# A change to a kernel

A Trainium2 kernel in raw Bass. Each change is traced through the code before it is run; then its result is given, and at the end why.

## The inputs

From the reference program:

~~~python
D_MODEL = 1024
BATCH = 1
SEQ = 512
DEPTH = 1
D_MIX = D_MODEL
DIFF_WIDTH = D_MIX // 2
DIFF_HEADS = 4
DIFF_QK_DIM = 64
DIFF_V_DIM = DIFF_WIDTH // DIFF_HEADS
NSA_WIDTH = D_MIX - DIFF_WIDTH
NSA_HEADS = 8
NSA_HEAD_DIM = NSA_WIDTH // NSA_HEADS
NSA_KV_HEADS = 2
NSA_GROUP = NSA_HEADS // NSA_KV_HEADS
CMP_BLOCK = 32
CMP_STRIDE = 16
CMP_HIDDEN = 256
SEL_BLOCK = 64
SEL_TOPK = 8
N_LOCAL_BLOCKS = 2
FORCE_BONUS = 1000.0
WINDOW = 512
Q_BLOCK = 128
SEL_Q_BLOCK = 32
RMS_EPS = 1e-6
NEG_BIG = -1e30
COL_DIFF_Q = DIFF_HEADS * 2 * DIFF_QK_DIM
COL_DIFF_K = DIFF_HEADS * 2 * DIFF_QK_DIM
COL_DIFF_V = DIFF_WIDTH
COL_DIFF_Z = DIFF_WIDTH
COL_NSA_Q = NSA_WIDTH
COL_NSA_KV = 6 * NSA_KV_HEADS * NSA_HEAD_DIM
COL_NSA_Z = NSA_WIDTH
COL_NSA_GATE = 3 * NSA_HEADS
IN_COLS = COL_DIFF_Q + COL_DIFF_K + COL_DIFF_V + COL_DIFF_Z + COL_NSA_Q + COL_NSA_KV + COL_NSA_Z + COL_NSA_GATE
D_CONV = 512
CONV_K = 3
N_HEADS = 8
HEAD_DIM = 64
D_ATTN = N_HEADS * HEAD_DIM
N_IDX_HEADS = 8
def setup_inputs(seed=0):
    out = dict(first_inputs(seed))
    for name, value in second_inputs(seed + 1).items():
        if name != "x":
            out[name + "_2"] = value
    return out
def setup_inputs(seed=0):
    import zlib
    import numpy as np
    out = dict(_drawn_inputs(seed))
    spreads = {}
    factors = {'norm_g': 2.673,
     'diff_q_norm_g': 4.71,
     'diff_k_norm_g': 5.756,
     'diff_lambda_q1': 34.09,
     'diff_lambda_k2': 3.112,
     'diff_subln_g': 4.824,
     'nsa_q_norm_g': 8.0,
     'nsa_k_norm_g': 8.0,
     'cmp_pos': 3.667,
     'cmp_b1': 8.0,
     'g_mix_2': 2.696,
     'b_gate_2': 8.0,
     'g_ffn_2': 11.792,
     'g_final_2': 7.745,
     'rel_bias_2': 3.434}
    for name, (base, spread) in spreads.items():
        noise = np.random.default_rng([zlib.crc32(name.encode()), seed]).standard_normal(out[name].shape)
        drawn = base * np.exp(spread * noise) if base else spread * noise
        out[name] = __import__('jax').numpy.asarray(drawn.astype(out[name].dtype))
    for name, factor in factors.items():
        out[name] = (out[name] * factor).astype(out[name].dtype)
    return out
~~~

## The kernel

This version passes the check below. Parts that the changes do not touch are left out, as marked.

~~~python
import math
from collections import Counter
from contextlib import ExitStack
import concourse.bass as bass
import numpy as np
from concourse import mybir
P = 128
T = 512
D = 1024
NT = T // P
ND = D // P
DH = 64
DIFF_HEADS = 4
NSA_HEADS = 8
# ... lines 15 to 17 left out
NCMP = (T - CMP_BLOCK) // CMP_STRIDE + 1
# ... lines 19 to 26 left out
LRING = 7
# ... lines 28 to 31 left out
EPS = 1e-6
# ... lines 33 to 40 left out
R_GDQ, R_GDK, R_GNQ, R_GKC, R_GKS, R_GKW, R_GSUB = 88, 89, 90, 91, 92, 93, 94
NROWS = 95
N_SMALL = 2
K_IDENT, K_ONES, K_MASK, K_CMASK, K_CVALID, K_STEP, K_END = 0, 128, 256, 768, 896, 1024, 1032
def shape_constants():
# ... lines 46 to 49 left out
    ones = np.kron(np.eye(2), np.ones((DH, DH)) / DH)
    c = np.arange(32)[None, None, :]
    t = np.arange(P)[:, None, None] + P * np.arange(NT)[None, :, None]
# ... lines 53 to 59 stand in the diff
    n = np.arange(BIASW) - (P - 1)
    large = MAX_EXACT + np.floor(np.log(np.maximum(n, 1) / MAX_EXACT) / math.log(MAX_DISTANCE / MAX_EXACT)
                                 * (BUCKETS - MAX_EXACT) + 1e-9).astype(np.int64)
    bucket = np.where(n < MAX_EXACT, n, np.minimum(large, BUCKETS - 1))
    onehot = ((np.arange(BUCKETS)[:, None] == bucket[None, :]) & ((n >= 0) & (n < T))[None, :]).astype(np.float32)
    return const, distance, onehot
class Tile:
    def __init__(self, c0, m, kind, idx):
        self.c0, self.m, self.kind, self.idx = c0, m, kind, idx
# ... lines 69 to 75 left out
        self.g, self.new, self.done = parts[0][0], [], []
# ... lines 77 to 81 left out
def build(nc, a, out):
# ... lines 83 to 90 left out
    def token_units(name, w, c0, kind, half, ktiles=ND, act=False):
# ... lines 92 to 135 left out
    left = {b: [] for b in range(8)}
# ... lines 137 to 140 left out
    def upto(name, n=1):
        count[name] += n
        return count[name]
# ... lines 144 to 146 left out
        waits, left[b] = left[b], None
        assert waits is not None
        return b, waits
    def later(delay, do):
        pending.append((slot_now[0] + delay, do))
# ... lines 152 to 184 left out
        t.ax_waits = ax_left.get(t.ax, [])
    NORM, AUX_COPY = ("dq", "dk", "nq", "kd"), ("viw",)
    AUXB = [(2, 3)]
# ... lines 188 to 196 stand in the diff
            t.x_in = upto("aux_in")
            left[t.bank] = [("aux_in", t.x_in)]
        elif t.kind in ("cmp", "kik"):
            t.ve = upto("ve_evac")
            left[t.bank] = [("ve_evac", t.ve)]
        elif t.kind in ("z", "nz"):
            t.norms, t.auxes = count["norm_done"], count["aux_done"]
            t.ve = upto("ve_evac")
            t.sc = upto("sc_evac")
            t.z = upto("z_done")
            left[t.bank] = [("ve_evac", t.ve)]
            later(1, lambda: emit("z_finish", t=t))
        elif t.kind == "hidden":
            t.hid = upto("hid_done", 2)
            left[6] = left[7] = [("hid_done", t.hid)]
        elif t.kind == "residual":
            t.res = upto("res_done")
            left[t.bank] = [("res_done", t.res)]
            emit("evacuate", t=t)
            emit("row", nth=norms_so_far[0], half=t.idx[0], i=t.idx[1], res=t.res)
            return
        elif t.kind in ("branch_a", "branch_b"):
            t.branch = upto("branch_done")
            left[t.bank] = [("branch_done", t.branch)]
        else:
            t.sc = upto("sc_evac")
            left[t.bank] = [("sc_evac", t.sc)]
        emit("evacuate", t=t)
# ... lines 225 to 229 left out
        left[t.aux_bank] = [("aux_copied", t.copied)]
        emit("aux", t=t)
    def sums(pair):
        banks = [take(AUXB[0]) for _ in pair]
        done = upto("aux_done")
        for t in pair:
            t.aux, t.root = done, upto("aux_root")
        for b, _ in banks:
            left[b] = [("aux_root", pair[1].root)]
        emit("sums", pair=pair, banks=[b for b, _ in banks], waits=[w for _, waits in banks for w in waits])
        later(1, lambda: emit("roots", pair=pair, banks=[b for b, _ in banks]))
    def finish(t):
        if t.kind in NORM:
            t.recip = upto("recip_done")
            t.normed = upto("norm_done")
            ax_left[t.ax] = [("norm_done", t.normed)]
        emit("finish", t=t)
    def follow(u):
        group = [t for t in u.tiles if t.kind in NORM + AUX_COPY]
# ... lines 249 to 262 stand in the diff
            return
        high_at, low_at = ((0, 1, 2, 3), (2, 3, 4, 5)) if size == 2 else ((0, 0, 1, 1), (1, 2, 3, 3))
        if nxt is nz_u[0]:
            low_at = (1, 2, 4, 5)
        for n, o in enumerate(range(0, ND * 256, PIECE)):
            if high_at[n]:
                later(high_at[n], lambda o=o: emit("high_piece", u=nxt, o=o))
# ... lines 270 to 273 left out
    def project(us, banks, size, before=None):
        for u in us:
            started = False
            for j, t in enumerate(u.tiles):
                if u.first:
                    t.bank, t.waits = take(banks)
# ... lines 280 to 287 left out
                    t.done = upto("tile_done") if end and u.last else None
# ... lines 289 to 325 left out
            t.done = upto("tile_done")
# ... lines 327 to 389 left out
    def small_arrays():
        first_pieces[0] += 1
        if first_pieces[0] != 2:
            return
        left[7], left[6] = [("rows_done", 1)], [("rows_done", 2)]
        emit("small_arrays")
    RING4, RING2 = (0, 1, 2, 3), (0, 1)
    AUXB[0] = (4, 5)
    def hidden(kv):
        t = Tile(0, P, "hidden", kv)
        t.bank, t.waits = 6, left[6] + left[7]
        left[6] = left[7] = None
        for half in range(2):
# ... lines 403 to 405 left out
        def turn_hidden():
            emit("turn_hidden", t=t)
            evacuated(t)
        later(1, turn_hidden)
    head_units = order[:2]
    head_tiles = head_units[0].tiles + head_units[1].tiles
    for t in head_tiles:
        t.bank, t.waits = take(RING4)
        t.done = upto("tile_done")
    for k in range(ND):
        h_hi_at[R_NORM, k] = ("h_hi_done", upto("h_hi_done"))
        h_lo_at[R_NORM, k] = ("h_lo_done", upto("h_lo_done"))
# ... lines 418 to 432 stand in the diff
    project(dk_u[:1], RING4, 4, small_arrays)
    hidden(0)
    key_waits, value_waits = [], []
    def first_keys():
        key_waits.extend(left[7])
        left[7] = [("kc_done", 1)]
        emit("keys", part=0)
    later(2, first_keys)
    later(3, lambda: emit("keys", part=1))
    later(4, lambda: emit("keys", part=2))
# ... lines 443 to 446 left out
        left[6] = [("kc_squares", 2)]
        emit("values")
    def scores(b):
        waits = left[6] + left[7]
        left[6] = left[7] = [("cmp_lg_done", b + 1)]
        emit("cmp", b=b, part=0, waits=waits)
        for part in range(1, 3):
            later(part, lambda part=part: emit("cmp", b=b, part=part, waits=None))
# ... lines 455 to 464 left out
    left[4], left[5], left[6] = None, None, None
    left[3] = left[7] = [("diff_evac", len(jobs["diff"]))]
    AUXB[0] = (2,)
    turn[RING2] = 0
    def ahead(which, steps, start=0):
        done = [0]
# ... lines 471 to 492 left out
    last_of_block = count["tile_done"]
    def heads_out(h):
        t = Tile(0, P, "heads", h)
        t.bank, t.waits = take(RING2)
        t.done = upto("tile_done")
        t.ve = upto("mix_done")
        left[t.bank] = [("mix_done", t.ve)]
# ... lines 500 to 524 left out
    left[4] = left[5] = pt_at[last.t:last.t + 2]
    left[3] = left[6] = pt_at[nsa_last[2].t:nsa_last[2].t + 2]
    left[2] = left[7] = [("o_out", NSA_HEADS // 2)]
# ... lines 528 to 537 left out
    left[4] = left[5] = left[6] = left[7] = None
# ... lines 539 to 563 left out
    left[3] = left[6] = pt_at[t_n - 2:t_n]
    left[2] = left[7] = [("o_out", (NSA_HEADS + DSA_HEADS) // 2)]
    left[4] = left[5] = [("lg_done", sub_n)]
    last_gate, last_gate_evac = count["tile_done"], count["sc_evac"]
# ... lines 568 to 580 left out
    ffn_at = dict(tile=count["tile_done"], n=ffn_u[0].n, waits=[left[b] for b in range(4)])
    assert ffn_u[0].n == out2_u[-1].n + 1
    emit("ffn", **ffn_at)
    count["tile_done"] += 4 * FFN_STEPS
    fresh[0] = None
    left[0], left[1] = [("gsilu", NFF - 1)], [("gsilu", NFF)]
    left[2], left[3] = [("act_done", NFF - 1)], [("act_done", NFF)]
    for j, u in enumerate(ffn_u):
        u.used = ("tile_done", ffn_at["tile"] + 2 * j + 2)
# ... lines 590 to 595 left out
    with ctx:
        def sb(name, shape, dt=F32):
            return ctx.enter_context(nc.sbuf_tensor(name, shape, dt))
        def sem(name):
            return ctx.enter_context(nc.semaphore(name))
        const = sb("const", [P, K_END])
        col = sb("col", [P, NROWS])
        relb = sb("relb", [BUCKETS, DSA_HEADS])
        rbc = sb("rbc", [P, T])
# ... lines 605 to 613 left out
        L = sb("L", [P, LRING, T])
        PT = sb("PT", [P, PRING, T])
        st = sb("st", [P, 304])
# ... lines 617 to 635 left out
            return v
        zflat = zs[:, :, :].rearrange("p a b -> p (a b)")
        dq, dk, nq, dv, kd = (region(2048 * j, 4, T) for j in range(5))
# ... lines 639 to 644 stand in the diff
        causal_distance = region(13312, T)
        pc = region(13824, 2, 512)
        cmp_w1 = [[region(4096, NPAIR // 2, CMP_HIDDEN), region(8192, NPAIR // 2, CMP_HIDDEN)],
# ... lines 648 to 653 left out
        def scratch(t):
            return L[0:t.m, t.ax[1], :]
# ... lines 656 to 673 left out
        def causal_window(i):
            return slice(T - P - P * i, T)
# ... lines 676 to 681 left out
        bank = [ctx.enter_context(nc.psum_tensor(f"bank{j}", [P, T], F32)) for j in range(8)]
        S_BANKS, T_BANKS, O_BANKS, DIFF_O, KEY_BANK, VALUE_BANK, CMP_BANKS = (4, 5), (6, 3), (7, 2), (7, 3), 7, 6, (6, 7)
# ... lines 684 to 690 stand in the diff
            o = base + 4 * (job.n % 8)
            return st[:, o:o + 2 * len(job.parts)]
        def stat(base, job, c, p):
            o = 2 * p + c
            return stats(base, job)[:, o:o + 1]
        def diff_coef(job, p):
            o = ST_DC + 2 * (job.n % 8) + p
            return st[:, o:o + 1]
        def columns(job, p):
            return slice(job.offset(p), job.offset(p + 1))
# ... lines 701 to 707 left out
            if t in turned_before:
                return t_end[turned_before[t]]
            return 0 if t in alternate or t < PRING else t_end[t - PRING]
# ... lines 711 to 717 stand in the diff
        hi_done, lo_done, part_done, tile_done = sem("hi_done"), sem("lo_done"), sem("part_done"), sem("tile_done")
        lo_dve = sem("lo_dve")
        sc_evac, ve_evac, res_done, branch_done = sem("sc_evac"), sem("ve_evac"), sem("res_done"), sem("branch_done")
        setup_done, eps_done = sem("setup_done"), sem("eps_done")
        lam_dot, lam_exp, zero_done = sem("lam_dot"), sem("lam_exp"), sem("zero_done")
        squares, base_done, roots, xn_done = sem("squares"), sem("base_done"), sem("roots"), sem("xn_done")
        h_hi_done, h_lo_done = sem("h_hi_done"), sem("h_lo_done")
        aux_in, aux_done, aux_root, aux_copied = sem("aux_in"), sem("aux_done"), sem("aux_root"), sem("aux_copied")
        recip_done, norm_done, kd_done = sem("recip_done"), sem("norm_done"), sem("kd_done")
        dve_step = sem("dve_step")
        s_done, lg_done, ex_done, p_done = sem("s_done"), sem("lg_done"), sem("ex_done"), sem("p_done")
        scale_done, tr_done, pt_done, pv_done = sem("scale_done"), sem("tr_done"), sem("pt_done"), sem("pv_done")
        pt_dve = sem("pt_dve")
        diff_evac, o_out, mix_done = sem("diff_evac"), sem("o_out"), sem("mix_done")
        flat_done, hid_mm, hid_done, kc_mm = sem("flat_done"), sem("hid_mm"), sem("hid_done"), sem("kc_mm")
        hid_copied, hid_turned = sem("hid_copied"), sem("hid_turned")
        kc_squares, kc_avg, kc_root, kc_done = sem("kc_squares"), sem("kc_avg"), sem("kc_root"), sem("kc_done")
        cmp_s_done, cmp_lg_done, cmp_ex_done, cmp_p_done = sem("cmp_s_done"), sem("cmp_lg_done"), sem("cmp_ex_done"), sem("cmp_p_done")
        diff_sums, diff_root, diff_recip, diff_out = sem("diff_sums"), sem("diff_root"), sem("diff_recip"), sem("diff_out")
        table_in, rows_mm = sem("table_in"), sem("rows_mm")
        rows_done, scratch_in, bias_in = sem("rows_done"), sem("scratch_in"), sem("bias_in")
        ix_s, ix_relu, ix_acc, topk_done = sem("ix_s"), sem("ix_relu"), sem("ix_acc"), sem("topk_done")
        conv_done = sem("conv_done")
        gsilu, act_done, a_hi_done, a_lo_done = sem("gsilu"), sem("act_done"), sem("a_hi_done"), sem("a_lo_done")
        ffn_half = sem("ffn_half")
        last_half, last_res = sem("last_half"), sem("last_res")
        gain_done, recip_last, y_act = sem("gain_done"), sem("recip_last"), sem("y_act")
        gfin_in, y_done, out_done = sem("gfin_in"), sem("y_done"), sem("out_done")
        bias_dram = nc.dram_tensor("bias_dram", [DSA_HEADS, BIASW], F32, kind="Internal").ap()
# ... lines 747 to 753 stand in the diff
        def wait_free(engine, waits):
            for name, value in waits:
                engine.wait_ge(by_name[name], value)
# ... lines 757 to 761 left out
        def act_done_at(u, j):
            return j + 1 if u.act0 == 0 else down_u[0].nk + u.act0
        def squares_at(nth, half, i):
# ... lines 765 to 776 stand in the diff
            toks = slice(P * i, P * i + P)
            n = P * (i + 1)
            if job.which == "diff":
                return dq[rows, g, toks], dk[rows, g, 0:n]
            if job.which == "nsa":
                return nq[rows, g, toks], kd[rows, 2 * job.br + (g // 2 != c), 0:n]
            return q2[rows, g, toks], k2[rows, 0:n]
        block = ctx.enter_context(nc.Block())
        @block.sync
        def _(sp):
            def load(u):
                if u.n >= 2:
                    wait_free(sp, [(order[u.n - 2].lo_by, order[u.n - 2].lo_end)])
                for src, c0, width in u.parts:
                    sp.dma_start(slot(raw, u.n, u)[:, :, c0:c0 + width], src).then_inc(raw_in[u.n % 2], 16)
# ... lines 792 to 797 left out
            sp.dma_start(const[:, :], a["const"]).then_inc(const_in, 16)
# ... lines 799 to 832 left out
        def _(pool_e):
# ... lines 834 to 840 left out
            def finish(t):
                if t.kind not in NORM:
                    return
                pool_e.wait_ge(recip_done, t.recip)
                pool_e.wait_ge(ve_evac, t.ve)
                r = scratch(t)
                x = dests[t.kind][:, t.idx, :]
                nc.gpsimd.tensor_tensor(kd[:, 2 * t.idx, :] if t.kind == "kd" else x, x, r, ALU.mult).then_inc(norm_done, 1)
# ... lines 849 to 868 left out
                if kind == "finish" and e["t"] is not nk_u.tiles[1]:
# ... lines 870 to 889 left out
        def _(sc):
            act_fn = nc.scalar.activation
            def head():
                for q in range(ND // 2):
# ... lines 894 to 902 left out
                    for k in (2 * q, 2 * q + 1):
                        if k >= 2:
                            sc.wait_ge(sq_added, max(k - 2, 1))
                        act_fn(square_rows[:, k % 2, :], x_t[:, k, :], ACT.Square).then_inc(sq_done, 1)
                sc.wait_ge(ss_mm, 1)
                act_fn(rbc[:, :], bank[4][:, :], ACT.Sqrt, scale=1.0 / D, bias=eps).then_inc(r_root, 1)
                act_fn(st[:, ST_RS:ST_RS + NT], bank[5][:, 0:2 * NT].rearrange("p (i c) -> p i c", c=2)[:, :, 0], ACT.Sqrt,
                       scale=1.0 / D, bias=eps).then_inc(r_root, 1)
            def split_hi(u, cols):
# ... lines 912 to 916 left out
                act_fn(w_hi[:, u.n % 2, cols], raw[:, u.n % 2, cols], ACT.Copy).then_inc(hi_done, 1)
            def split_act_hi(u):
# ... lines 919 to 922 left out
                for o, k, nk in act_pieces(u):
                    act_fn(h_hi[:, o:o + nk, :], act[:, k:k + nk, :], ACT.Copy).then_inc(a_hi_done, 1)
            def row_scale(i):
                return st[:, ST_RR + i:ST_RR + i + 1]
            def evacuate(t):
# ... lines 928 to 930 left out
                src = bank[t.bank][0:t.m, :]
                if kind == "hidden":
                    sc.wait_ge(hid_turned, t.done)
                    for j in range(2):
                        act_fn(hid[:, idx, j, :], bank[6 + j][:, 0:2 * NCMP], ACT.Silu,
# ... lines 936 to 958 stand in the diff
                    if t.z > 2:
                        sc.wait_ge(z_done, t.z - 2)
                    act_fn(z_tanh[:, t.z % 2, :], mix(idx + (4 if kind == "nz" else 0)), ACT.Tanh, scale=0.5).then_inc(sc_evac, 1)
                    return
                sc.wait_ge(tile_done, t.done)
                if kind in AUX_COPY:
                    wait_free(sc, t.ax_waits)
                    act_fn(scratch(t), src, ACT.Copy).then_inc(aux_in, 1)
# ... lines 967 to 969 left out
                if kind == "dv":
                    if idx[1] == 0:
                        sc.wait_ge(r_done, 2)
                    act_fn(dv[:, idx[1], 0:256], src[:, 0:256], ACT.Copy, scale=row_scale(idx[1])).then_inc(sc_evac, 1)
# ... lines 974 to 977 left out
                if kind == "iq":
                    act_fn(iq[:, idx, :], src, ACT.Copy).then_inc(sc_evac, 1)
                if kind == "q2":
                    act_fn(q2[:, idx, :], src, ACT.Copy, scale=-(DH ** -0.5)).then_inc(sc_evac, 1)
                if kind in ("cb", "cc", "cx"):
                    dst = dict(cb=ya, cc=cc, cx=cx)[kind][:, idx, :]
                    act_fn(dst, src, ACT.Copy).then_inc(sc_evac, 1)
                if kind == "gate":
# ... lines 986 to 989 left out
                    act_fn(gate(idx), src, ACT.Tanh, scale=0.5, bias=col[:, R_BGATE + idx:R_BGATE + idx + 1])\
                        .then_inc(sc_evac, 1)
# ... lines 992 to 999 stand in the diff
                act_fn(x, x, ACT.Copy, scale=st[:, ST_RR + i:ST_RR + i + 1]).then_inc(y_act, 1)
                if i == NT - 1:
                    sc.wait_ge(y_act, NT)
                    sc.dma_start(out[0, T - P:T, 0:LAST_COLS], x).then_inc(out_done, 16)
            def last_rows(half, i, res):
                x, o = xres[:, i, 512 * half:512 * half + 512], (ST_SS2 if half else ST_SS) + i
                base, seen = ST_BASE + i, squares_at(3, half, i)
                if half and i == NT - 1:
# ... lines 1008 to 1011 left out
                    x, base, seen = x[:, 256:512], ST_LAST, seen + 1
                sc.wait_ge(res_done, res)
                act_fn(L[:, 2 + i, 0:x.shape[1]], x, ACT.Square, accum_out=st[:, o:o + 1]).then_inc(squares, 1)
                if half:
                    sc.wait_ge(squares, seen)
                    sc.wait_ge(base_done, 4 if i == NT - 1 else 3)
                    act_fn(st[:, ST_RS + i:ST_RS + i + 1], st[:, o:o + 1], ACT.Sqrt, scale=1.0 / D,
                           bias=st[:, base:base + 1]).then_inc(roots, 1)
                if half and i != NT - 2:
                    scaled(i)
            def row(nth, half, i, res):
# ... lines 1023 to 1031 left out
                if half:
                    sc.wait_ge(squares, squares_at(nth, half, i))
                    sc.wait_ge(base_done, nth)
                    act_fn(st[:, ST_RS + i:ST_RS + i + 1], st[:, o:o + 1], ACT.Sqrt, scale=1.0 / D,
                           bias=st[:, ST_BASE + i:ST_BASE + i + 1]).then_inc(roots, 1)
            def attend(which, k):
                js = jobs[which]
                if which == "diff" and 0 <= k - LAG - 2 < len(js):
                    job = js[k - LAG - 2]
                    sc.wait_ge(pv_done, job.n + 1)
                    for p, (g, i) in enumerate(job.parts):
                        ins = act_fn(oacc[:, i, P * g:P * g + P], bank[DIFF_O[job.n % 2]][:, P * p:P * p + P], ACT.Copy,
                                     scale=stat(ST_C2, job, 0, p))
                    ins.then_inc(diff_evac, 1)
                if 0 <= k - LAG < len(js):
                    job = js[k - LAG]
                    w, rows = job.width, NCMP if job.compressed else P
# ... lines 1049 to 1095 left out
            for kind, e in plan:
# ... lines 1097 to 1111 left out
                if kind == "transpose_norm":
                    for t in e["tiles"]:
                        sc.wait_ge(tile_done, t.done)
                        act_fn(h_hi[:, t.idx, :], bank[t.bank][:, :], ACT.Copy,
                               scale=col[:, e["gain"] + t.idx:e["gain"] + t.idx + 1]).then_inc(h_hi_done, 1)
# ... lines 1117 to 1131 left out
                if kind == "diff_norm" and e["m"] == 0:
                    sc.wait_ge(diff_sums, DIFF_HEADS * NT)
                    act_fn(st[:, ST_DSS + 16:ST_DSS + 32], st[:, ST_DSS:ST_DSS + 16], ACT.Sqrt, scale=1.0 / P,
                           bias=eps).then_inc(diff_root, 1)
# ... lines 1136 to 1145 left out
                if kind == "ffn":
                    n0, t0 = e["n"], e["tile"]
                    def ffn_step(f, first=False):
# ... lines 1149 to 1151 left out
                        for j in range(2):
# ... lines 1153 to 1155 left out
                            act_fn(L[:, j, :], bank[j][:, :], ACT.Silu).then_inc(gsilu, 1)
                        sc.wait_ge(raw_in[n0 % 2], f * 16 + (ffn_u[0].arrived + 16))
                        sc.wait_ge(tile_done, f * 4 + (t0 + 2))
                        act_fn(w_hi[:, n0 % 2, :], raw[:, n0 % 2, :], ACT.Copy).then_inc(hi_done, 1)
# ... lines 1160 to 1164 left out
        def _(ve):
            v = nc.vector
            count_, sums_ = [0], [0]
            def chain(ins):
                ins.then_inc(dve_step, 1)
                count_[0] += 1
                ve.wait_ge(dve_step, count_[0])
            def spread(x, *dims):
                return bass.AP(x.tensor, x.offset, [list(x.ap[0])] + [list(d) for d in dims])
            v.memset(eps, EPS).then_inc(eps_done, 1)
            def head():
                for q in range(ND // 2):
                    for k in (2 * q, 2 * q + 1):
                        ve.wait_ge(h_hi_done, k + 1)
                        v.scalar_tensor_tensor(h_lo[:, k, :], x_t[:, k, :], col[:, R_NORM + k:R_NORM + k + 1],
                                               h_hi[:, k, :].bitcast(F32), ALU.mult, ALU.subtract).then_inc(h_lo_done, 1)
                    for k in (2 * q, 2 * q + 1):
                        if k == 0:
                            continue
                        ve.wait_ge(sq_done, k + 1)
                        if k > 1:
# ... lines 1186 to 1203 stand in the diff
                    v.tensor_tensor_reduce(out=lam_in[:, 2 * j, :], in0=lam_in[:, 2 * j, :], in1=lam_in[:, 2 * j + 1, :],
# ... lines 1205 to 1210 stand in the diff
                chain(v.tensor_scalar(neglam, st[:, ST_LAM:ST_LAM + 1], -LAM_INIT, None, ALU.add))
                ve.wait_ge(rows_mm, 1)
                v.tensor_scalar(bias_row[:, T:BIASW], bank[7][0:DSA_HEADS, 0:BIASW - T], -1.0, None, ALU.mult).then_inc(rows_done, 1)
                ve.wait_ge(rows_mm, 2)
                v.tensor_scalar(bias_row[:, 0:T], bank[6][0:DSA_HEADS, 0:T], -1.0, None, ALU.mult).then_inc(rows_done, 1)
# ... lines 1216 to 1229 stand in the diff
                    if kind == "nz" and idx == 0:
                        ve.wait_ge(norm_done, t.norms)
                        ve.wait_ge(aux_done, t.auxes)
                    v.tensor_tensor(x, src[:, :], rbc[:, :], ALU.mult).then_inc(ve_evac, 1)
                if kind == "residual":
                    half, i = idx
                    x = xres[:, i, 512 * half:512 * half + 512]
                    if t is down_u[-1].tiles[-1]:
                        ve.wait_ge(last_half, 1)
                        v.tensor_tensor(x, src[:, :], x, ALU.add).then_inc(last_res, 1)
                        last_row(NT - 2)
                        ve.wait_ge(tile_done, t.done)
# ... lines 1242 to 1245 left out
                    ve.wait_ge(tile_done, t.done)
                    if t in out1_u[0].tiles:
                        ve.wait_ge(x_in[i], 16)
                    if t in merged_tiles:
                        v.scalar_tensor_tensor(x, src[:, :], 0.5, x, ALU.mult, ALU.add).then_inc(res_done, 1)
                    else:
                        v.tensor_tensor(x, src[:, :], x, ALU.add).then_inc(res_done, 1)
                if kind == "cmp":
                    ve.wait_ge(tile_done, t.done)
# ... lines 1255 to 1282 left out
            def finish(t):
                if t.kind in NORM:
                    ve.wait_ge(aux_root, t.root)
                    r = scratch(t)
                    v.reciprocal(r, r).then_inc(recip_done, 1)
                    if t.kind == "kd":
                        ve.wait_ge(recip_done, t.recip)
                        for kv in range(KVH):
                            rows, from_ = slice(DH * (1 - kv), DH * (1 - kv) + DH), slice(DH * kv, DH * kv + DH)
                            ins = v.tensor_tensor(kd[rows, 2 * t.idx + 1, :], kda[from_, t.idx, :], r[from_, :], ALU.mult)
                        ins.then_inc(kd_done, 1)
                    return
                blocks = bank[t.aux_bank][:, :].rearrange("p (i c) -> p i c", c=P)
                ve.wait_ge(aux_done, t.aux)
                if t.kind == "viw":
                    v.tensor_copy(v2, blocks[:, :, 0:DH])
                    v.tensor_scalar(iw, blocks[:, :, DH:DH + 8], 8 ** -0.5 * DH ** -0.5, None, ALU.mult)\
                        .then_inc(aux_copied, 1)
# ... lines 1301 to 1310 left out
            def logits(job):
                for c in range(2):
# ... lines 1313 to 1317 left out
                    for p, (g, i) in enumerate(job.parts):
                        n = P * (i + 1)
                        x = L[:, r % LRING, columns(job, p)]
                        src, bias = bank[S_BANKS[c]][:, columns(job, p)], causal_distance[:, causal_window(i)]
# ... lines 1322 to 1326 left out
                        else:
                            chain(v.tensor_tensor(x, src, spread(bh[:, 2 * g + c, n - 1:n], [-1, n]), ALU.add))
                            src, bias = x, pm_of(i)
# ... lines 1330 to 1494 left out
            for kind, e in plan:
# ... lines 1496 to 1520 left out
                if kind == "hidden" and e["half"] == 1:
                    ve.wait_ge(hid_mm, e["t"].done)
                    for j in range(2):
                        rows = slice(DH * j, DH * j + 2 * NCMP)
# ... lines 1525 to 1560 left out
                if kind == "index":
                    i, w = 1 + e["m"] // 4, P * (2 + e["m"] // 4)
                    for r in (2 * e["m"], 2 * e["m"] + 1):
                        h = r % DSA_HEADS
                        ve.wait_ge(ix_relu, r + 1)
                        src = L[:, r % 4, 0:w]
# ... lines 1567 to 1599 left out
        def _(pe):
            mm = nc.tensor.matmul
# ... lines 1602 to 1615 left out
            def matmuls(u, t, j, ks, end, part, fresh):
# ... lines 1617 to 1646 left out
                if last:
                    ins.then_inc(tile_done, 1)
                elif part is not None:
                    ins.then_inc(part_done, 1)
            def last_columns(u, t, j, ks):
                hi, lo = slot(w_hi, u.n, u), slot(w_lo, u.n, u)
                cols = slice(P * j, P * j + P)
                for half in range(2):
# ... lines 1655 to 1661 left out
                    ins.then_inc((last_half, tile_done)[half], 1)
            def aux(t):
                pe.wait_ge(aux_in, t.x_in)
                wait_free(pe, t.aux_waits)
                dst = bank[t.aux_bank]
                for i in range(NT):
                    ins = nc.tensor.transpose(dst[:, P * i:P * i + t.m], scratch(t)[:, P * i:P * i + P],
# ... lines 1669 to 1675 stand in the diff
                for n, t in enumerate(pair):
                    for half in range(2):
                        rows = slice(DH * half, DH * half + DH)
                        o = DH * (half ^ n)
                        ins = mm(bank[banks[half]][o:o + DH, :], ones[rows, rows], scratch(t)[rows, :], start=True, stop=True)
                ins.then_inc(aux_done, 1)
# ... lines 1682 to 1797 left out
            def turn_hidden(t):
                pe.wait_ge(hid_copied, t.done)
                for j in range(2):
                    rows = slice(DH * j, DH * j + 2 * NCMP)
                    ins = nc.tensor.transpose(bank[6 + j][:, 0:2 * NCMP], hidden_rows[rows, :], ident[rows, rows])
                ins.then_inc(hid_turned, 1)
            def keys(part):
# ... lines 1805 to 1812 left out
                if part == 1:
                    pe.wait_ge(kc_squares, 1)
                    mm(bank[KEY_BANK][:, P:P + 2 * NCMP], ones, kc[:, :], start=True, stop=True).then_inc(kc_avg, 1)
# ... lines 1816 to 1824 left out
            def cmp_scores(b, waits):
# ... lines 1826 to 1828 left out
                for m in range(2):
                    for i in range(NT):
                        for half in range(2):
                            rows, o = slice(DH * half, DH * half + DH), P * m + 32 * i
                            ins = mm(bank[CMP_BANKS[half]][:, o:o + NCMP], nq[rows, 2 * b + m, P * i:P * i + P],
                                     kc_t[rows, NCMP * b:NCMP * b + NCMP], start=True, stop=True)
                            if m == 1 and i == NT - 1:
                                ins.then_inc(cmp_s_done, 1)
            idle_rows = vc[:, :, :].rearrange("p a b -> p (a b)")
            pe.wait_ge(zero_done, 1)
            for n in range(18):
# ... lines 1840 to 1859 stand in the diff
                            if p == 0:
                                pe.wait_ge(hi_done, 2 * q + j + 1)
# ... lines 1862 to 1864 left out
                        ins = mm(bank[t.bank][:, :], slot(w, j, head_units[j])[:, k, t.c0:t.c0 + P], x[:, k, :],
                                 start=k == 0 and p == 0, stop=k == ND - 1 and p == 2)
                        if k == ND - 1 and p == 2:
                            ins.then_inc(tile_done, 1)
                    if k % 2 and k < ND - 1:
                        ins.then_inc(part_done, 1)
            for kind, e in plan:
# ... lines 1872 to 1928 left out
                if kind == "index":
                    i, w = 1 + e["m"] // 4, P * (2 + e["m"] // 4)
                    for half in range(2):
                        r = 2 * e["m"] + half
                        rows = slice(DH * half, DH * half + DH)
# ... lines 1934 to 1974 left out
def vector_columns(given):
    rows = [given["norm_g"], given["g_mix_2"], given["g_ffn_2"], given["b_gate_2"], given["conv_w_2"], given["cmp_b1"],
            given["cmp_pos"]]
    rows = [x.reshape(-1, P) for x in rows]
# ... lines 1979 to 1993 left out
    ins = {name: nc.dram_tensor(f"in_{name}", x.shape, mybir.dt.from_np(x.dtype), kind="ExternalInput").ap()
           for name, x in arrays.items()}
# ... lines 1996 to 1999 left out
~~~

## The check

Each version is built for the chip and then run in the instruction-level simulator with its race detector on. The run must end, and the outputs must be finite and agree with the reference within bounds. A version can fail by a data race, a semaphore race, a deadlock, NaN or inf, wrong values, a read of memory that it has not written, or a refusal by the build. The simulator fills memory that was never written with NaN and refuses most reads of bytes that still belong to an earlier tile.

## Change 1, to the kernel above

~~~diff
--- before.py
+++ after.py
@@ -53,7 +53,6 @@
     ok = (c * CMP_STRIDE + CMP_BLOCK - 1 <= t) & (c < NCMP)
     steps = [np.where(p < DH, 2.0 ** (2 * g + 1), 2.0 ** (2 * g + 2)) for g in range(NSA_HEADS // 2)]
     steps += [np.full((P, 1), 4.0 ** (h + 1)) for h in range(DIFF_HEADS)]
-    steps = [-(DH ** -0.5) * x for x in steps]
     const = np.concatenate([np.eye(P), ones, mask, np.where(ok, 0.0, BIG).reshape(P, -1),
                             np.where(ok, 1.0, 0.0).reshape(P, -1)] + steps, 1).astype(np.float32)
     distance = np.maximum(dist, 0).astype(np.float32)
@@ -188,9 +187,9 @@
     def evacuated(t):
         if t.kind in NORM:
             ax_slot(t)
+            t.x_in = upto("aux_in")
+            t.eps = upto("eps_added")
             t.ve = upto("ve_evac")
-            t.x_in = upto("aux_in")
-            t.squared = upto("row_squares") if t.kind in ("dk", "kd") else None
             left[t.bank] = [("ve_evac", t.ve)]
         elif t.kind in AUX_COPY:
             ax_slot(t)
@@ -249,14 +248,14 @@
         if not group:
             return
         if group[0].kind in NORM:
-            later(1, lambda: sums(group))
+            later(2, lambda: sums(group))
         else:
             later(1, lambda: [aux(t) for t in group])
         if group[0].kind == "kd":
-            later(3, lambda: finish(group[0]))
-            later(5, lambda: finish(group[1]))
+            later(4, lambda: finish(group[0]))
+            later(6, lambda: finish(group[1]))
             return
-        later(3, lambda: [finish(t) for t in group])
+        later(4 if group[0].kind in NORM else 3, lambda: [finish(t) for t in group])
     def split_ahead(u, nxt, size):
         emit("split", u=nxt, of=u)
         if nxt.hi_n == 1:
@@ -418,15 +417,13 @@
     head_part = [upto("part_done") for _ in range(ND // 2 - 1)]
     for u in head_units:
         u.used = ("tile_done", u.tiles[-1].done)
-    left[4] = left[5] = [("r_root", 2)]
+    left[4] = left[5] = [("r_root", 2), ("setup_done", 2)]
     emit("head")
     emit("split", u=order[2], of=order[1])
     for o in range(0, PIECE * len(head_part), PIECE):
         emit("high_piece", u=order[2], o=o)
-    for t in head_tiles[:2]:
-        evacuated(t)
     emit("high_piece", u=order[2], o=PIECE * len(head_part))
-    for t in head_tiles[2:]:
+    for t in head_tiles:
         evacuated(t)
     for u in head_units:
         follow(u)
@@ -639,6 +636,7 @@
         square_rows, square_sum = region(2048, 2, T), region(3072, T)
         ones_all, lam_in = region(3584, P), region(3712, 4, DH)
         z_tanh = region(15104, 2, T)
+        eps_rows = L[:, 6, :]
         x_t = zs[:, :, :].rearrange("p a b -> p (a b)").rearrange("p (k n) -> p k n", n=T)
         vd = region(10240, 2, NT, P)
         oacc = region(11264, NT, 512)
@@ -684,7 +682,7 @@
         LAST_BANK, LAST_COLS = 4, 384
         ST_MN, ST_SM, ST_RS, ST_EPS, ST_NEGLAM, ST_SS, ST_RR, ST_LAM = 0, 32, 64, 80, 81, 84, 92, 96
         ST_SS2, ST_BASE, ST_LAST = 224, 228, 232
-        ST_CMN, ST_CSM, ST_TOP, ST_DSS, ST_C2, ST_DC = 100, 116, 132, 160, 256, 288
+        ST_CMN, ST_CSM, ST_TOP, ST_DSS, ST_C2, ST_DC, ST_GNQ, ST_GDQ = 100, 116, 132, 160, 256, 288, 216, 220
         eps = st[:, ST_EPS:ST_EPS + 1]
         neglam = st[:, ST_NEGLAM:ST_NEGLAM + 1]
         def stats(base, job):
@@ -711,7 +709,7 @@
         const_in, cols_in = sem("const_in"), sem("cols_in")
         xt_in, head_in = [sem(f"xt_in{k}") for k in range(ND)], [sem(f"head_in{j}") for j in range(ND)]
         sq_done, sq_added, ss_mm, r_root, r_done = sem("sq_done"), sem("sq_added"), sem("ss_mm"), sem("r_root"), sem("r_done")
-        z_done, ones_done, row_squares = sem("z_done"), sem("ones_done"), sem("row_squares")
+        z_done, ones_done, eps_added = sem("z_done"), sem("ones_done"), sem("eps_added")
         small_in, w1_in = sem("small_in"), [sem(f"w1_in{j}") for j in range(4)]
         x_in = [sem(f"x_in{i}") for i in range(NT)]
         raw_in = [sem("raw_in0"), sem("raw_in1")]
@@ -747,7 +745,7 @@
         by_name = dict(hi_done=hi_done, lo_done=lo_done, lo_dve=lo_dve, aux_in=aux_in, ve_evac=ve_evac, sc_evac=sc_evac, hid_done=hid_done, res_done=res_done,
                        branch_done=branch_done, aux_root=aux_root, aux_done=aux_done, aux_copied=aux_copied,
                        norm_done=norm_done, cmp_lg_done=cmp_lg_done, h_lo_done=h_lo_done,
-                       h_hi_done=h_hi_done, r_root=r_root,
+                       h_hi_done=h_hi_done, r_root=r_root, setup_done=setup_done,
                        rows_done=rows_done, mix_done=mix_done, gsilu=gsilu, act_done=act_done, part_done=part_done,
                        tile_done=tile_done, diff_evac=diff_evac, pt_done=pt_done, pt_dve=pt_dve, lg_done=lg_done, o_out=o_out, ix_relu=ix_relu, kc_done=kc_done,
                        kc_squares=kc_squares)
@@ -765,12 +763,8 @@
             return 2 * NT * (nth - 1) + NT * half + i + 1
         def normed_at(nth, i):
             return (NT + 2) * (nth - 1) + i + 1
-        gains = dict(dk=lambda idx: col[:, R_GDK:R_GDK + 1], kd=lambda idx: col[:, R_GKS + idx:R_GKS + idx + 1])
-        def steps_at(kind, idx):
-            o = K_STEP + idx + (NSA_HEADS // 2 if kind == "dq" else 0)
-            return const[:, o:o + 1]
-        def step_value(kind, idx, half):
-            return -(DH ** -0.5) * (2.0 ** (2 * idx + 1 + half) if kind == "nq" else 4.0 ** (idx + 1))
+        gains = dict(dq=lambda idx: st[:, ST_GDQ + idx:ST_GDQ + idx + 1], dk=lambda idx: col[:, R_GDK:R_GDK + 1],
+                     nq=lambda idx: st[:, ST_GNQ + idx:ST_GNQ + idx + 1], kd=lambda idx: col[:, R_GKS + idx:R_GKS + idx + 1])
         dests = dict(dq=dq, dk=dk, nq=nq, kd=kda)
         def operands(job, c, g, i):
             rows = slice(DH * c, DH * c + DH)
@@ -936,23 +930,13 @@
                                bias=col[:, R_B1 + 2 * idx + j:R_B1 + 2 * idx + j + 1]).then_inc(hid_done, 1)
                     return
                 if kind in NORM:
-                    if t.x_in == 1:
-                        sc.wait_ge(setup_done, 1)
-                    sc.wait_ge(ve_evac, t.ve)
+                    sc.wait_ge(tile_done, t.done)
                     wait_free(sc, t.ax_waits)
-                    x = dests[kind][:, idx, :]
-                    for half in range(2):
-                        from_, rows = slice(DH * half, DH * half + DH), slice(DH * (half ^ idx % 2), DH * (half ^ idx % 2) + DH)
-                        scale = 1.0 / step_value(kind, idx, half) if kind in ("dq", "nq") else 1.0
-                        if idx % 2 or kind == "nq":
-                            ins = act_fn(scratch(t)[rows, :], x[from_, :], ACT.Square, scale=scale)
-                        elif half == 0:
-                            ins = act_fn(scratch(t), x, ACT.Square, scale=scale)
-                    if t.squared:
-                        ins.then_inc(row_squares, 1)
-                        sc.wait_ge(row_squares, t.squared)
-                        ins = act_fn(x, x, ACT.Copy, scale=gains[kind](idx))
-                    ins.then_inc(aux_in, 1)
+                    if idx % 2:
+                        act_fn(scratch(t)[0:DH, :], src[DH:P, :], ACT.Square)
+                        act_fn(scratch(t)[DH:P, :], src[0:DH, :], ACT.Square).then_inc(aux_in, 1)
+                    else:
+                        act_fn(scratch(t), src, ACT.Square).then_inc(aux_in, 1)
                     return
                 if kind in ("z", "nz"):
                     sc.wait_ge(ve_evac, t.ve)
@@ -992,8 +976,8 @@
             def roots_of(pair, banks):
                 sc.wait_ge(aux_done, pair[0].aux)
                 for n, t in enumerate(pair):
-                    act_fn(scratch(t)[0:DH, :], bank[banks[n]][0:DH, :], ACT.Sqrt, bias=eps[0:DH, :])
-                    act_fn(scratch(t)[DH:P, :], bank[banks[1 - n]][DH:P, :], ACT.Sqrt, bias=eps[DH:P, :]).then_inc(aux_root, 1)
+                    act_fn(scratch(t)[0:DH, :], bank[banks[n]][0:DH, :], ACT.Sqrt)
+                    act_fn(scratch(t)[DH:P, :], bank[banks[1 - n]][DH:P, :], ACT.Sqrt).then_inc(aux_root, 1)
             def scaled(i):
                 x = zs[:, i, 0:D if i < NT - 2 else LAST_COLS]
                 sc.wait_ge(recip_last, i + 1)
@@ -1186,18 +1170,11 @@
                             ve.wait_ge(sq_added, k - 1)
                         v.tensor_tensor(square_sum, square_rows[:, 0, :] if k == 1 else square_sum, square_rows[:, k % 2, :],
                                         ALU.add).then_inc(sq_added, 1)
-                ve.wait_ge(r_root, 1)
-                v.reciprocal(rbc[:, :], rbc[:, :]).then_inc(r_done, 1)
-                ve.wait_ge(r_root, 2)
-                chain(v.reciprocal(st[:, ST_RR:ST_RR + NT], st[:, ST_RS:ST_RS + NT]))
-                v.tensor_scalar(st[:, ST_SS:ST_SS + NT], st[:, ST_RR:ST_RR + NT], 0.5, None, ALU.mult).then_inc(r_done, 1)
-                ve.wait_ge(r_done, 2)
                 ve.wait_ge(const_in, 16)
-            def small_arrays():
-                ve.wait_ge(cols_in, 16)
                 ve.wait_ge(small_in, 16 * N_SMALL)
-                v.tensor_scalar(col[:, R_GDK:R_GDK + 1], col[:, R_GDK:R_GDK + 1], col[:, R_GDQ:R_GDQ + 1], None, ALU.mult)
-                v.tensor_scalar(col[:, R_GKC:R_GKC + 3], col[:, R_GKC:R_GKC + 3], col[:, R_GNQ:R_GNQ + 1], None, ALU.mult)
+                for r, base in ((R_GNQ, 0), (R_GDQ, 4)):
+                    v.tensor_scalar(st[:, ST_GNQ + base:ST_GNQ + base + 4], const[:, K_STEP + base:K_STEP + base + 4],
+                                    col[:, r:r + 1], -(DH ** -0.5), ALU.mult, ALU.mult)
                 v.tensor_scalar(col[:, R_BGATE:R_BGATE + 16], col[:, R_BGATE:R_BGATE + 16], 0.5, None, ALU.mult)
                 v.tensor_scalar(col[:, R_GSUB:R_GSUB + 1], col[:, R_GSUB:R_GSUB + 1], 0.5 * (1.0 - LAM_INIT), None, ALU.mult)
                 for j in range(2):
@@ -1205,6 +1182,15 @@
                                            scale=1.0, scalar=0.0, op0=ALU.mult, op1=ALU.add,
                                            accum_out=st[:, ST_LAM + j:ST_LAM + j + 1]).then_inc(lam_dot, 1)
                 v.tensor_tensor(causal_distance, causal_distance, mask, ALU.add).then_inc(setup_done, 1)
+                ve.wait_ge(r_root, 1)
+                v.tensor_scalar(eps_rows, bank[4][:, :], EPS / D, EPS * EPS, ALU.mult, ALU.add).then_inc(setup_done, 1)
+                v.reciprocal(rbc[:, :], rbc[:, :]).then_inc(r_done, 1)
+                ve.wait_ge(r_root, 2)
+                chain(v.reciprocal(st[:, ST_RR:ST_RR + NT], st[:, ST_RS:ST_RS + NT]))
+                v.tensor_scalar(st[:, ST_SS:ST_SS + NT], st[:, ST_RR:ST_RR + NT], 0.5, None, ALU.mult).then_inc(r_done, 1)
+                ve.wait_ge(r_done, 2)
+                ve.wait_ge(setup_done, 2)
+            def small_arrays():
                 ve.wait_ge(lam_exp, 1)
                 chain(v.tensor_tensor(st[:, ST_LAM:ST_LAM + 1], st[:, ST_LAM + 3:ST_LAM + 4],
                                       st[:, ST_LAM + 2:ST_LAM + 3], ALU.subtract))
@@ -1216,14 +1202,11 @@
             def evacuate(t):
                 kind, idx, src = t.kind, t.idx, bank[t.bank]
                 if kind in NORM:
-                    ve.wait_ge(tile_done, t.done)
+                    ve.wait_ge(aux_in, t.x_in)
+                    v.tensor_tensor(scratch(t), scratch(t), eps_rows, ALU.add).then_inc(eps_added, 1)
                     if kind in ("nq", "kd") and idx == 0:
                         ve.wait_ge(hid_mm, 2)
-                    if kind in ("dq", "nq"):
-                        v.scalar_tensor_tensor(dests[kind][:, idx, :], src[:, :], steps_at(kind, idx), rbc[:, :],
-                                               ALU.mult, ALU.mult).then_inc(ve_evac, 1)
-                    else:
-                        v.tensor_tensor(dests[kind][:, idx, :], src[:, :], rbc[:, :], ALU.mult).then_inc(ve_evac, 1)
+                    v.tensor_scalar(dests[kind][:, idx, :], src[:, :], gains[kind](idx), None, ALU.mult).then_inc(ve_evac, 1)
                 if kind in ("z", "nz"):
                     x = mix(idx + (4 if kind == "nz" else 0))
                     ve.wait_ge(tile_done, t.done)
@@ -1669,7 +1652,7 @@
                                               ident[0:t.m, 0:t.m])
                 ins.then_inc(aux_done, 1)
             def sums(pair, banks, waits):
-                pe.wait_ge(aux_in, pair[1].x_in)
+                pe.wait_ge(eps_added, pair[1].eps)
                 wait_free(pe, waits)
                 if pair[0].aux == 1:
                     pe.wait_ge(const_in, 16)
@@ -1840,20 +1823,20 @@
                 mm(bank[4][:, 0:P], idle_rows, idle_rows, start=True, stop=True)
             def head():
                 for k in range(ND):
-                    if k == ND - 2:
-                        pe.wait_ge(ones_done, 1)
-                        pe.wait_ge(sq_added, ND - 1)
-                        mm(bank[4][:, :], ones_all, square_sum, start=True, stop=True)
-                        for i in range(NT):
-                            ins = mm(bank[5][:, 2 * i:2 * i + 2], square_sum[:, P * i:P * i + P], ones_all[:, 0:2],
-                                     start=True, stop=True)
-                        ins.then_inc(ss_mm, 1)
                     q = k // 2
                     products = [(n, p) for n in range(4) for p in range(3)]
                     if k < 2:
                         products = [(n, p) for p in range(3) for n in range(4)]
                     for n, p in products:
                         t, j = head_tiles[n], n // 2
+                        if k == ND - 1 and (n, p) == (2, 0):
+                            pe.wait_ge(ones_done, 1)
+                            pe.wait_ge(sq_added, ND - 1)
+                            mm(bank[4][:, :], ones_all, square_sum, start=True, stop=True)
+                            for i in range(NT):
+                                ins = mm(bank[5][:, 2 * i:2 * i + 2], square_sum[:, P * i:P * i + P], ones_all[:, 0:2],
+                                         start=True, stop=True)
+                            ins.then_inc(ss_mm, 1)
                         if n == 0 and p < 2:
                             wait_free(pe, [(h_hi_at, h_lo_at)[p][R_NORM, k]])
                         if k % 2 == 0 and n % 2 == 0:
~~~

### Trace

1. Hunks, in order.
 - `shape_constants`: the step columns of `const` lose the factor -(DH^-0.5).
 - `evacuated`: NORM tiles count `aux_in`, then the new `eps_added`, then `ve_evac`; `row_squares` goes.
 - `follow`: NORM `sums` moves from +1 to +2, `finish` from 3 to 4, kd from 3/5 to 4/6.
 - Plan head: banks 4 and 5 also wait for `setup_done` 2; all four head tiles are evacuated after the last high piece.
 - `eps_rows = L[:, 6, :]`; `ST_GNQ` 216, `ST_GDQ` 220; semaphore `eps_added`; `by_name` gains `setup_done`; `gains` covers all four kinds.
 - ScalarE: `Square` reads PSUM directly; the `Sqrt` loses its bias.
 - VectorE: setup moves into `head`, `eps_rows` is written, the NORM evacuation is rewritten.
 - TensorE: `sums` waits on `eps_added`; the sum of squares moves from k=6 to the middle of k=7.

2. Is the mathematics the same? Before, y = src/s with s² = ss/D + EPS, and the divisor was sqrt(mean(y²)+EPS). Multiplied by s, it becomes sqrt(mean(src²) + EPS·ss/D + EPS²). `eps_rows` is `bank[4]*EPS/D + EPS*EPS`, exactly that term. It is added to each of 64 rows, and `ones` holds 1/64, so the mean returns it once. `Sqrt` without a bias is then right.

3. Gains. Before, dq carried step·(-1/8) and the gain product sat in dk. Now dq = src·step·g_dq·(-1/8) and dk = src·g_dk, so the product is unchanged. For nq the factor g_nq leaves the three columns from R_GKC (89+2=91 up to 93) and enters `ST_GNQ`. That covers kc, ks and kw alike, and `scores` reads nq with kc, so the scores keep their value. The nq step differs by half; `const` holds it per partition (p < DH), and `scalar` operands are read per partition. The factor is applied once, since the constant lost it.

4. Swapped halves. For idx odd, scratch rows 0:64 hold src rows 64:128. In `sums` with n=1, half=1: rows 64:128 (squares of src 0:64) go to `o = 64*(1^1) = 0` in `banks[1]`. `roots_of` reads `bank[banks[1 - 1]][DH:P]` for the upper rows and `bank[banks[1]][0:DH]` for the lower. Both land on their own half. `ss` is broadcast over partitions, so the swap does not disturb epsilon.

5. New names in `st`. Columns 216 to 223 end where `ST_SS2` 224 begins. `ST_DSS` 160 is seen up to 192; `ST_TOP` 132 lies below; `ST_C2` starts at 256. They are written by VectorE before `setup_done` and read by VectorE after `ve.wait_ge(setup_done, 2)`. VectorE is strict FIFO, and the Trainium skill's warning that a same-engine read needs a semaphore is met by that wait.

6. Who writes `eps_rows`, and is bank 4 safe? VectorE waits `r_root` 1, which ScalarE raises after reading bank 4, itself after `ss_mm`. ScalarE may then read bank 5 while VectorE reads bank 4: different banks, so no collision. The first `take(AUXB[0])` returns 4 with waits `r_root` 2 and `setup_done` 2, and `by_name` holds the latter. The PE overwrite of bank 4 is ordered. The two `setup_done` increments both come from VectorE in order, so a wait for 1 is not ambiguous.

7. NORM chain for head tile 0. ScalarE waits `tile_done`, squares the bank into scratch, `aux_in` 1. VectorE waits `aux_in` 1, adds epsilon, `eps_added` 1, then reads the same bank, `ve_evac` 1. ScalarE's read of the bank precedes VectorE's, so one bank never has two readers. In the odd case the first `Square` has no increment, but the second one behind it in ScalarE's FIFO carries it. `left[t.bank]` on `ve_evac` covers both readers. `sums` for the pair waits `pair[1].eps` = 2, which covers tile 0 too.

8. `finish`. VectorE waits `aux_root`, takes the reciprocal, then for kd waits `recip_done` and reads `kda`. `kda` was written by VectorE's earlier `tensor_scalar`; the reciprocal behind it in the FIFO has completed. Pool waits `recip_done` and `ve_evac`. The removed ScalarE rewrite of dk and kda leaves no reader depending on it.

9. Removed waits. `cols_in` in `small_arrays`: VectorE's `head` reads `col` for `h_lo` after `h_hi_done`; whether ScalarE waited `cols_in` before it is in lines left out, though the same read stood there before. `sc.wait_ge(setup_done, 1)`: ScalarE's later reads of the halved `R_BGATE` come after `dv`, which waits `r_done` 2, raised after the setup in VectorE's order; `roots_of` also waits on `aux_done`, behind `eps_added`.

10. Moved sum of squares. At k=7, (n,p)=(2,0), PE waits `sq_added` 7. The squares need only ScalarE and VectorE `head` work. Could VectorE owe PE something behind its `r_root` wait? The printed VectorE head makes only `h_lo` and squares before it; the weight low parts for the head units come from left-out lines, with `lo_done` distinct from `lo_dve`. No cycle is visible. Writing banks 4 and 5 inside the accumulation of banks 0 to 3 clears bits only in 4 and 5. `ins` is reassigned by the next `mm` before its increment.

11. Earlier setup. `lam_in` (3712 to 3968) and `causal_distance` are read after `small_in`. `lam_in` lies in dk's region, and dk is evacuated after `head`, so moving the reduction earlier only helps. `lam_exp` is still waited for in `small_arrays`, after both `lam_dot` increments. `lam_in`'s loader is left out.

12. Delays. `ax_left[t.ax]` is set in `finish`, now one step later. A scratch reused before that would get stale waits. The ring size is in the left-out `ax_slot`, so this stays a risk, not a finding. The same holds for `nz`, whose `t.norms` counts finishes already planned, and for the switch `AUXB[0] = (2,)`; scores and keys take several steps before it.

13. Lifetime of `eps_rows`. Slot 6 of seven is also written by `logits` at r=6. That write is VectorE's own, the printed NORM units are evacuated before the attention stage, and VectorE's wait on `recip_done` in the kd `finish` covers their reads of slot 6. A scratch in slot 6 would break it; the slot rule is left out, and no printed line puts one there.

14. No fault follows from the printed lines. The riskiest new access is the read of `L[:, 6, :]` in each NORM evacuation, ordered after its write by `ve.wait_ge(setup_done, 2)`; the bank 4 read is closed by the added `("setup_done", 2)`. What remains are the unseen scratch ring and delay interplay. The forecast is that the version passes.

Verdict before the run: it passes the check (chance of passing: 70 in 100).

### Result

The version passed the check.

## Why change 1 passed

A near version failed with a data race:

~~~text
PsumBankConflict: PSUM bank conflict (core 0): Activation READ(bank4) and the earlier DVE READ(bank4) both use PSUM bank 4, partitions 0-31, and nothing orders them: the earlier instruction is DVE instruction #26 and engine Activation is only synchronized with DVE instructions through #16.
[cut]
~~~

From that version to this one:

~~~diff
--- before.py
+++ after.py
@@ -1183,7 +1183,6 @@
                                            accum_out=st[:, ST_LAM + j:ST_LAM + j + 1]).then_inc(lam_dot, 1)
                 v.tensor_tensor(causal_distance, causal_distance, mask, ALU.add).then_inc(setup_done, 1)
-                ve.wait_ge(ss_mm, 1)
+                ve.wait_ge(r_root, 1)
                 v.tensor_scalar(eps_rows, bank[4][:, :], EPS / D, EPS * EPS, ALU.mult, ALU.add).then_inc(setup_done, 1)
-                ve.wait_ge(r_root, 1)
                 v.reciprocal(rbc[:, :], rbc[:, :]).then_inc(r_done, 1)
                 ve.wait_ge(r_root, 2)
~~~

The tightest place is bank 4 after the sum of squares. Two engines read it: ScalarE with `act_fn(rbc[:, :], bank[4][:, :], ACT.Sqrt, ...)` and VectorE with the new `v.tensor_scalar(eps_rows, bank[4][:, :], ...)`.

In the near version VectorE waited `ss_mm` 1, the same value that releases ScalarE's Sqrt. Nothing ordered the two reads. The message reports this as Activation READ(bank4) against DVE READ(bank4), DVE #26, with Activation synchronized only through DVE #16. Bank 4 is named; #26 is likely the `eps_rows` instruction, since the edit around it is the only difference.

In this version `ve.wait_ge(r_root, 1)` stands before the read. The Sqrt itself raises `r_root` on completion, so VectorE starts after ScalarE has left the bank.

The message supplies the checker's rule: two engines' reads of one bank and quadrant need an order. The Trainium skill's PSUM page agrees, saying that a ScalarE read beside a VectorE read of one bank and quadrant raises `PSUM_COLLISION` and returns mostly wrong data. The near version on a chip: not run.

The later reuse of bank 4 is ordered by `left[4] = left[5] = [("r_root", 2), ("setup_done", 2)]`. In the NORM evacuation, `ve.wait_ge(aux_in, t.x_in)` similarly puts VectorE's read of a tile bank after ScalarE's squares.

The trace in hindsight. The forecast was right. Step 6 decided it: VectorE waits `r_root` 1, which ScalarE raises after reading bank 4; the near version's message confirms that this wait is needed. Step 7 applies the same rule to the tile banks. No conclusion is false, but step 10 misdescribes one detail: besides `h_lo` and the squares, the new VectorE `head` also does the waits on `const_in` and `small_in` and the setup instructions before its `r_root` wait. None of the printed ones waits for TensorE, so no cycle follows.

Steps 9 to 13 rested partly on left-out lines: the `cols_in` wait, the weight low parts, the loader of `lam_in`, the scratch choice in `ax_slot`, and whether any scratch uses slot 6. The pass settles the doubts about the scratch ring, delays and slot 6 for this build in the simulator only; a chip run is not run.

To carry over. When a change adds a second engine's read of a PSUM bank, check that it waits on a completion increment of the first engine's read, not on the matmul increment that releases both.
